# A change to a kernel

A Trainium2 kernel in Tile. Each change is traced through the code before it is run; then its result is given, and at the end why.

## The inputs

From the reference program:

~~~python
D_MODEL = 1024
BATCH = 1
SEQ = 128
DEPTH = 2
DEC_BATCH = 1
DEC_SEQ = 512
PAST_LEN = 128
GRID_W = 64
EPS = 1e-6
MLA_HEADS = 8
MLA_NOPE = 64
MLA_ROPE = 32
MLA_QK = MLA_NOPE + MLA_ROPE
MLA_V = 64
MLA_Q_RANK = 384
MLA_KV_RANK = 256
MLA_WIDTH = MLA_HEADS * MLA_V
ROPE_THETA = 10000.0
ATTN_BLOCK = 128
GDN_HEADS = 4
GDN_DK = 128
GDN_DV = 128
GDN_KW = GDN_HEADS * GDN_DK
GDN_VW = GDN_HEADS * GDN_DV
GDN_CHUNK = 64
CONV_W = 5
CM_GROUPS = 4
CM_CHUNK = 128
CM_WIDTH = 512
CM_GW = CM_WIDTH // CM_GROUPS
N_BRANCH = 3
BRANCH_W = 512
SPLIT_SIZES = (MLA_Q_RANK, MLA_KV_RANK, MLA_ROPE, MLA_WIDTH,
               2 * GDN_KW + GDN_VW, 2 * GDN_HEADS, 2 * GDN_HEADS, GDN_VW,
               CM_WIDTH, CM_WIDTH, CM_WIDTH, N_BRANCH * D_MODEL)
D_IN = sum(SPLIT_SIZES)
kernel_name = "hybrid_mla_gdn_chunkmlp_prefix_diffusion_step"
~~~

The reference program's inputs, by name, type and shape:

~~~text
x_prompt: float32 [1, 128, 1024]
x_sample: float32 [1, 512, 1024]
cache_ckv: float32 [1, 2, 128, 256]
cache_krope: float32 [1, 2, 128, 32]
state_gdn: float32 [1, 2, 2, 4, 128, 128]
c: float32 [1, 1024]
c_ctx: float32 [1024]
norm_g: float32 [2, 1024]
w_mod: float32 [2, 1024, 3072]
b_mod: float32 [2, 3072]
w_in: float32 [2, 1024, 7856]
q_a_norm: float32 [2, 384]
w_uq: float32 [2, 384, 768]
kv_a_norm: float32 [2, 256]
w_ukv: float32 [2, 256, 1024]
q_norm: float32 [2, 96]
k_norm: float32 [2, 96]
conv_w: float32 [2, 5, 1536]
a_log: float32 [2, 2, 4]
dt_bias: float32 [2, 2, 4]
gdn_onorm: float32 [2, 128]
cm_ln_g: float32 [2, 512]
cm_ln_b: float32 [2, 512]
w_s: float32 [2, 4, 128, 128]
b_s: float32 [2, 4, 128]
w_branch: float32 [2, 3, 512, 1024]
w_o: float32 [2, 1024, 1024]
~~~

## The kernel

This version passes the check below. Parts that the changes do not touch are left out, as marked.

~~~python
from contextlib import ExitStack
import concourse.bass as bass
import concourse.tile as tile
from concourse import mybir
from concourse._compat import with_exitstack
F32 = mybir.dt.float32
F32R = mybir.dt.float32r
I32 = mybir.dt.int32
AF = mybir.ActivationFunctionType
ALU = mybir.AluOpType
AX = mybir.AxisListType
PSUM = bass.MemoryType.PSUM
P = 128
NT = 640
NL = 512
HF = 320
KM = 8
DEPTH = 2
NB = {"G": 13, "V": 3, "qkv": 8, "C": 5, "D": 6, "ld": 1, "th": 3, "iv": 8, "Q": 8, "R": 12, "raw": 3, "hi": 3, "lo": 3}
EPS = 1e-6
HP = 100000
QK_SCALE = 96.0 ** -0.5
GELU_C = 0.7978845608028654
GELU_A = 0.044715
B_CQ, B_CKV, B_ZA, B_QKV, B_ZB, B_CU, B_CV, B_ZC, B_GL = 0, 3, 5, 9, 21, 25, 29, 33, 37
BLOCK_COLS = (
# ... lines 27 to 30 left out
    + [2736 + 128 * j for j in range(4)]
    + [3248 + 128 * j for j in range(4)]
    + [3760 + 128 * j for j in range(4)]
    + [4272 + 128 * j for j in range(4)]
    + [4784 + 128 * j for j in range(24)]
)
class Kern:
    pass
@with_exitstack
def trunk_kernel(ctx: ExitStack, tc: tile.TileContext, a, o, depth=DEPTH, dump=None):
    nc = tc.nc
    V, S, G, PE = nc.vector, nc.scalar, nc.gpsimd, nc.tensor
    const = ctx.enter_context(tc.tile_pool(name="const", bufs=1))
    lay = ctx.enter_context(tc.tile_pool(name="lay", bufs=2))
    sb = ctx.enter_context(tc.tile_pool(name="sb", bufs=2))
    ps = ctx.enter_context(tc.tile_pool(name="ps", bufs=2, space=PSUM))
    uid = [0]
    def T(shape, tag, dt=F32, bufs=None, pool=None):
        uid[0] += 1
        kw = {} if bufs is None else {"bufs": bufs}
        return (pool or sb).tile(shape, dt, tag=tag, name=f"{tag}_{uid[0]}", **kw)
    def pdense():
        return T([P, 512], "dn", pool=ps, bufs=2)
    def p1():
        return T([P, 512], "mm", pool=ps, bufs=2)
    def p2():
        return T([P, 1024], "p2", pool=ps, bufs=2)
    def X(tag, shape, dt=F32):
        return T(shape, tag, dt, bufs=NB[tag])
    def rsqrt(v, y, w):
        V.tensor_scalar(w.bitcast(I32), v.bitcast(I32), 1, None, ALU.logical_shift_right)
        V.tensor_scalar(y.bitcast(I32), w.bitcast(I32), -1.0, float(0x5F3759DF), ALU.mult, ALU.add)
        for _ in range(3):
            V.tensor_tensor(w, v, y, ALU.mult)
            V.scalar_tensor_tensor(w, w, -0.5, y, ALU.mult, ALU.mult)
            V.scalar_tensor_tensor(y, w, 1.5, y, ALU.add, ALU.mult)
        return y
    def R(shape):
        return X("R", shape)
    def dbg(name, t):
        if dump and name in dump:
            nc.sync.dma_start(dump[name], t)
    def cload(name, shape):
        t = T(shape, "c_" + name, pool=const)
        nc.sync.dma_start(t, a[name])
        return t
    cc = cload("cc", [P, KM, 2])
    ident = cload("ident", [P, P])
    dram = ctx.enter_context(tc.tile_pool(name="dram", bufs=1, space=bass.MemoryType.DRAM))
    xt = [None] * KM
    xsrc = [a["xT"][:, k, :] for k in range(KM)]
    masks = T([P, 2, P], "c_masks", pool=const)
    LE, GE = range(2)
    ones = T([P, P], "c_ones", pool=const)
    V.memset(ones, 1.0)
    strict = T([P, 2, P], "c_strict", F32R, pool=const)
    m01 = T([P, 2], "c_m01", pool=const)
    halves = T([P, 2], "c_halves", pool=const)
    i16 = T([P, 16], "c_i16", pool=const)
    msk16 = T([P, 32], "c_msk16", pool=const)
    cos = T([P, 6, 32], "c_cos", pool=const)
    sin = T([P, 6, 32], "c_sin", pool=const)
    ropeT = T([P, NT], "c_ropeT", pool=const)
    s32 = T([P, KM, 32], "c_s32", pool=const)
    V.memset(s32, 0.0)
    cth = T([P, KM, 2], "c_cth", pool=const)
    S.activation(cth, cc, AF.Tanh, scale=0.5)
    V.scalar_tensor_tensor(cth, cth, 1.0, cc, ALU.add, ALU.mult)
    V.tensor_scalar(s32[:, :, 0:2], cth, 0.5, None, ALU.mult)
    def wload(src):
        w = X("raw", [P, 512])
        nc.sync.dma_start(w[:, 0 : src.shape[1]], src)
        return w
    def split_w(w, hi, lo):
        S.copy(hi, w)
        V.tensor_tensor(lo, w, hi, ALU.subtract)
    def wsplit(src, m=P):
        n = src.shape[1]
        w, hi, lo = wload(src), X("hi", [P, 512], F32R), X("lo", [P, 512], F32R)
        with tc.high_priority(HP):
            split_w(w[:, 0:n], hi[:, 0:n], lo[:, 0:n])
        return [(hi[:, c : c + m], lo[:, c : c + m]) for c in range(0, n, m)]
    def mm3(out, ah, al, bh, bl, start, stop):
        PE.matmul(out, ah, bh, start=start, stop=False)
        PE.matmul(out, ah, bl, start=False, stop=False)
        PE.matmul(out, al, bh, start=False, stop=stop)
    def dense(wk, xh, xl, evac, m=P):
        for hf in range(2):
            acc = pdense()
            cs = slice(hf * HF, hf * HF + HF)
            for k, (wh, wl) in enumerate(wk):
                mm3(acc[0:m, 0:HF], wh, wl, xh[k][:, cs], xl[k][:, cs], k == 0, k == len(wk) - 1)
            with tc.high_priority(HP):
                evac(acc[0:m, 0:HF], hf * HF, hf * HF + HF)
    def dense_side(blocks):
        acc = []
        for n in range(len(blocks)):
            if n == 0:
                acc.append((pdense(), pdense()))
            else:
                p_ = p2()
                acc.append((p_[:, 0:512], p_[:, 512:1024]))
        def run(xh, xl):
            for k in range(KM):
                for (wk, m, evac), ac in zip(blocks, acc):
                    for hf in range(2):
                        cs = slice(hf * HF, hf * HF + HF)
                        mm3(ac[hf][0:m, 0:HF], wk[k][0], wk[k][1], xh[k][:, cs], xl[k][:, cs], k == 0, k == KM - 1)
            for (wk, m, evac), ac in zip(blocks, acc):
                with tc.high_priority(HP):
                    for hf in range(2):
                        evac(ac[hf][0:m, 0:HF], hf * HF, hf * HF + HF)
        return run
    class Mod:
        def __init__(self, l):
            self.l = l
            self.bm = T([P, 24], "bmod", pool=lay)
            nc.sync.dma_start(self.bm, a["b_mod"][l])
            self.ng = T([P, KM], "normg", pool=lay)
            nc.sync.dma_start(self.ng, a["norm_g"][l])
            self.raw = T([P, 24, 2], "mod", pool=lay)
            self.sc = T([P, KM, 2], "scale", pool=lay)
            self.gate = T([P, KM, 2], "gate", pool=lay)
        def groups(self, gs, psum=p2):
            acc = psum()
            for k in range(KM):
                if k and k % 2 == 0:
                    yield
                for i, g in enumerate(gs):
                    w = X("G", [P, 512])
                    nc.sync.dma_start(w, a["w_mod"][self.l, g, k])
                    for h in range(2):
                        q = 2 * i + h
                        PE.matmul(acc[32 * q : 32 * q + 32, 0:256], s32[:, k, :], w[:, 256 * h : 256 * h + 256], start=(k == 0), stop=(k == KM - 1), tile_position=(0, 32 * q))
            rows = T([P, 256], "mrow", bufs=1)
            V.tensor_copy(rows, acc[:, 0:256])
            pm = p1()
            for b in range(2):
                PE.transpose(pm[:, b * P : (b + 1) * P], rows[:, b * P : (b + 1) * P], ident)
            for i, g in enumerate(gs):
                tiles = slice(4 * g, 4 * g + 4)
                m = self.raw[:, tiles, :]
                bc = lambda v: v.unsqueeze(2).broadcast_to([P, 4, 2])
                bm = bc(self.bm[:, tiles]).rearrange("p (h b) c -> p h b c", b=2)
                src = pm[:, 0:256].rearrange("p (b i h c) -> p i h b c", b=2, i=2, h=2)[:, i, :, :, 0:2]
                V.tensor_tensor(m.rearrange("p (h b) c -> p h b c", b=2), src, bm, ALU.add)
                ks = slice(4 * (g % 2), 4 * (g % 2) + 4)
                if g // 2 == 1:
                    V.scalar_tensor_tensor(self.sc[:, ks, :], m, 1.0, bc(self.ng[:, ks]), ALU.add, ALU.mult)
                if g // 2 == 2:
                    V.tensor_scalar(self.gate[:, ks, :], m, 0.25, None, ALU.mult)
            yield
    STREAMS = ((0, NL, 0), (NL, NT, 1))
    def norm_add(k):
        if k == 0:
            nsum[0] = X("C", [P, NT])
        sq = nsum[0] if k == 0 else X("C", [P, NT])
        S.activation(sq, xt[k], AF.Square)
        if 0 < k < KM - 1:
            V.tensor_tensor(nsum[0], nsum[0], sq, ALU.add)
        return sq
    def norm_end(sq):
        pn = p2()
        for n, s_ in enumerate((nsum[0], sq)):
# ... lines 195 to 208 left out
    def make_h(rs, md, k):
        n = X("qkv", [P, NT])
        hi = T([P, NT], f"hh{k}", F32R, bufs=1)
        lo = T([P, NT], f"hl{k}", F32R, bufs=1)
        for c0, c1, s in STREAMS:
            cs, shift = slice(c0, c1), md.raw[:, k, s : s + 1]
            V.scalar_tensor_tensor(n[:, cs], xt[k][:, cs], md.sc[:, k, s : s + 1], rs[:, cs], ALU.mult, ALU.mult)
            S.activation(hi[:, cs], n[:, cs], AF.Identity, bias=shift)
            V.scalar_tensor_tensor(lo[:, cs], n[:, cs], shift, hi[:, cs], ALU.add, ALU.subtract)
        return hi, lo
    def tanh2(psrc, tag="th"):
        t = X("th", [P, HF])
        S.activation(t, psrc, AF.Tanh, scale=0.5)
        return t
    def split2(f):
        hi = X("qkv", [P, NT], F32R)
        S.copy(hi, f)
        lo = X("qkv", [P, NT], F32R)
        V.tensor_tensor(lo, f, hi, ALU.subtract)
        return hi, lo
    def spill(t):
        uid[0] += 1
        d_ = dram.tile([P, NT], F32, tag=f"sp{uid[0]}", name=f"sp{uid[0]}")
        nc.sync.dma_start(d_, t)
        return d_
    mods = []
    nsum = [None]
    def first_weights(l):
        return wsplit(a["w_small"][l], 48), wsplit(a["w_in"][l, B_QKV, 0]) + wsplit(a["w_in"][l, B_QKV, 1])
    def layer(l, md, hh, hl, fill, early):
        K = Kern()
        def lvec(name, shape, src=None):
            t = T(shape, "l_" + name, pool=lay)
            nc.sync.dma_start(t, a[name][l] if src is None else src)
            return t
        def win(b, evac):
            dense(wsplit(a["w_in"][l, b, 0]) + wsplit(a["w_in"][l, b, 1]), hh, hl, evac)
        convw = lvec("conv_w", [P, 12, 5])
        onorm = lvec("gdn_onorm", [P, 1])
        def conv_buf():
            buf = X("C", [P, NT + 8])
            G.memset(buf[:, 0:2], 0.0)
            G.memset(buf[:, 514:518], 0.0)
            G.memset(buf[:, 646:648], 0.0)
            def evac(acc, c0, c1):
                if c0 == 0:
                    S.copy(buf[:, 2:322], acc)
                else:
                    S.copy(buf[:, 322:514], acc[:, 0:192])
                    S.copy(buf[:, 518:646], acc[:, 192:320])
            return buf, evac
        def conv_silu(j, buf, outs):
            cv = X("C", [P, 644])
            S.activation(cv, buf[:, 0:644], AF.Copy, scale=convw[:, j, 0:1])
            for w in range(1, 5):
                V.scalar_tensor_tensor(cv, buf[:, w : w + 644], convw[:, j, w : w + 1], cv, ALU.mult, ALU.add)
            th = X("C", [P, 644])
            S.activation(th, cv, AF.Tanh, scale=0.5)
            V.scalar_tensor_tensor(outs[0], th[:, 0:512], 1.0, cv[:, 0:512], ALU.add, ALU.mult)
            V.scalar_tensor_tensor(outs[1], th[:, 516:644], 1.0, cv[:, 516:644], ALU.add, ALU.mult)
        smallT = X("C", [48, NT])
        begun, ev_q = conv_buf()
        ws, wq = early or first_weights(l)
        dense_side([(ws, 48, lambda acc, c0, c1: V.tensor_copy(smallT[:, c0:c1], acc)), (wq, P, ev_q)])(hh, hl)
        if l == 0:
            late_constants()
        pt = p1()
        for t in range(5):
            PE.transpose(pt[:, 48 * t : 48 * t + 48], smallT[:, t * P : (t + 1) * P], ident[0:48, 0:48])
        tok = T([P, 5, 48], "tok", bufs=1)
        V.tensor_copy(tok, pt[:, 0:240].rearrange("p (a b) -> p a b", b=48))
        nc.sync.dma_start(o["new_krope"][l], tok[:, 4, 0:32])
        alog = lvec("a_log", [P, 8], a["a_log"][l].partition_broadcast(P))
        dtb = lvec("dt_bias", [P, 8], a["dt_bias"][l].partition_broadcast(P))
        nea = T([P, 8], "nea", bufs=1)
        S.activation(nea, alog, AF.Exp)
        V.tensor_scalar(nea, nea, -1.0, None, ALU.mult)
        bc58 = lambda v: v.unsqueeze(1).broadcast_to([P, 5, 8])
        xa = T([P, 5, 8], "g_xa", bufs=1)
        V.tensor_tensor(xa, tok[:, :, 32:40], bc58(dtb), ALU.add)
        ya = T([P, 5, 8], "g_ya", bufs=1)
        S.activation(ya, xa, AF.Abs)
        S.activation(ya, ya, AF.Exp, scale=-1.0)
# ... lines 292 to 297 left out
        acc = T([P, 5, 8], "g_acc", bufs=1)
# ... lines 299 to 322 left out
        E = T([P, 5, 5, 8], "g_E", bufs=1)
# ... lines 324 to 329 left out
        def qkv_head(h, begun=()):
            out = []
            for n, j in enumerate((h, 4 + h, 8 + h)):
                t = X("qkv", [P, 5, P])
                if n < len(begun):
                    buf = begun[n]
                else:
                    buf, evac = conv_buf()
                    win(B_QKV + j, evac)
                conv_silu(j, buf, (t[:, 0:4, :], t[:, 4, :]))
                out.append(t)
            return out
        def gdn_head(h, qT, kT, vT):
# ... lines 343 to 395 left out
            Y = inverse(Bc, br2)
# ... lines 397 to 400 left out
                dbg(f"Yb{l}", Y[1])
            vn = [X("V", [P, 5, P]), X("V", [P, 5, P])]
            z = X("V", [P, 5, P])
            st = []
            for d in range(2):
                s0 = T([P, P], "Q", bufs=NB["Q"])
                nc.sync.dma_start(s0, a["state"][l, d, h])
                st.append(s0)
            zdone = [0] * 5
            def vnew(d, t, rp):
                pvn = p1()
                PE.matmul(pvn[:, 0:P], Y[d][:, t, :], rp, start=True, stop=True)
                vs = None
                if t != (3, 0)[d]:
                    vs = X("Q", [P, P])
                    S.activation(vs, pvn[:, 0:P], AF.Copy, scale=res[:, d, t : t + 1])
                S.activation(vn[d][:, t, :], pvn[:, 0:P], AF.Copy, scale=br2[:, d, t : t + 1])
                return vs
            def att_out(t, acc_z):
                po = p1()
                PE.matmul(po[:, 0:P], at[0][:, t, :], vn[0][:, t, :], start=True, stop=False)
                PE.matmul(po[:, 0:P], at[1][:, t, :], vn[1][:, t, :], start=False, stop=True)
                if acc_z:
                    V.tensor_tensor(z[:, t, :], po[:, 0:P], z[:, t, :], ALU.add)
                else:
                    V.tensor_copy(z[:, t, :], po[:, 0:P])
            for d in range(2):
                vs = vnew(d, 4, vt[:, 4, :])
                pc = p1()
                PE.matmul(pc[:, 0:P], kt_[:, 4, :], vs, start=True, stop=True)
                sc_ = T([P, P], "Q", bufs=NB["Q"])
                S.copy(sc_, pc[:, 0:P])
                nc.sync.dma_start(o["new_state"][l, d, h], sc_)
            att_out(4, False)
            for step in range(4):
                for d in range(2):
                    t = step if d == 0 else 3 - step
                    col = 4 * d + h
                    pks = p1()
                    PE.matmul(pks[:, 0:P], kT[:, t, :], st[d], start=True, stop=True)
                    PE.matmul(pks[:, P : 2 * P], qT[:, t, :], st[d], start=True, stop=True)
                    rp = T([P, P], "Q", bufs=NB["Q"])
                    V.scalar_tensor_tensor(rp, pks[:, 0:P], nE[:, d, t, col : col + 1], vt[:, t, :], ALU.mult, ALU.add)
# ... lines 444 to 480 left out
        def inverse(B, br2):
# ... lines 482 to 492 left out
            MIR = [16 * (j // 16) + 15 - j % 16 for j in range(32)]
# ... lines 494 to 509 left out
            LT = X("iv", [P, 5, 32])
# ... lines 511 to 535 left out
            Y = [X("G", [P, 5, P]), X("G", [P, 5, P])]
            for d in range(2):
                G.memset(Y[d], 0.0)
            YT = X("iv", [P, 5, 64])
# ... lines 540 to 593 left out
        def silu_block(b, tag):
            zt = X(tag, [P, NT])
            def evac(acc, c0, c1):
                th = tanh2(acc)
                V.scalar_tensor_tensor(zt[:, c0:c1], th, 1.0, acc, ALU.add, ALU.mult)
            win(b, evac)
            return zt
        def gelu_block(b, tag):
            gt_ = T([P, NT], tag, bufs=1)
            def evac(acc, c0, c1):
                q_ = X("th", [P, HF])
                S.activation(q_, acc, AF.Square)
                V.scalar_tensor_tensor(q_, q_, 1.0 / GELU_A, acc, ALU.add, ALU.mult)
                S.activation(q_, q_, AF.Tanh, scale=GELU_C * GELU_A)
                V.scalar_tensor_tensor(gt_[:, c0:c1], q_, 1.0, acc, ALU.add, ALU.mult)
            win(b, evac)
            return gt_
        heads = [qkv_head(0, [begun]), qkv_head(1)]
        gd = [gdn_head(0, *heads[0])]
        next(gd[0])
        gd.append(gdn_head(1, *heads[1]))
        next(gd[1])
        next(gd[0])
        next(gd[0], None)
        gv = [gelu_block(B_CV + q, f"ya{q}") for q in range(4)]
        heads.append(qkv_head(2))
        gd.append(gdn_head(2, *heads[2]))
        next(gd[2])
        next(gd[1])
        next(gd[1], None)
        with tc.high_priority(HP):
            vnt = []
            mv = T([P, 5, 2], "mv", bufs=1)
            for t in range(5):
                pt = pdense()
                for q in range(4):
                    PE.transpose(pt[:, q * P : (q + 1) * P], gv[q][:, t * P : (t + 1) * P], ident)
# ... lines 631 to 634 left out
                S.copy(vx, pt)
                vnt.append(vx)
            lv = R([P, 5])
            V.tensor_scalar(lv, mv[:, :, 1], 4.0 * EPS, None, ALU.add)
# ... lines 639 to 641 left out
        cu = [gelu_block(B_CU + q, f"ya{4 + q}") for q in range(4)]
        heads.append(qkv_head(3))
        gd.append(gdn_head(3, *heads[3]))
        next(gd[3])
        next(gd[2])
        next(gd[2], None)
        brC = []
        wsT = X("C", [P, 4, P])
        nc.sync.dma_start(wsT, a["w_sT"][l])
        bsb = X("C", [P, 512])
        nc.sync.dma_start(bsb, a["b_s"][l].partition_broadcast(P))
        lng = lvec("cm_ln_g", [P, 4])
        lnb = lvec("cm_ln_b", [P, 4])
        prs = pdense()
        PE.matmul(prs, ones, wsT.rearrange("p a b -> p (a b)"), start=True, stop=True)
        b2 = X("C", [P, 4, P])
        for q in range(4):
            V.scalar_tensor_tensor(b2[:, q, :], prs[:, q * P : (q + 1) * P], lnb[:, q : q + 1], bsb[:, q * P : (q + 1) * P], ALU.mult, ALU.add)
        lngh = T([P, 4], "lngh", bufs=1)
        V.tensor_scalar(b2, b2, 0.5, None, ALU.mult)
# ... lines 662 to 678 left out
        left = [0]
        def mod_fill():
            if fill:
                next(fill[0])
                left[0] = (left[0] + 1) % 4
                if left[0] == 0:
                    fill.pop(0)
        def branch(n, brs):
            bh, bl = [], []
            for q, f in enumerate(brs):
                if n == 0:
                    mod_fill()
                if n < 2:
                    u = X("ld", [P, NT])
                    nc.sync.dma_start(u, f)
                    f = silu_block((B_ZA, B_ZB)[n] + q, "C")
                    V.tensor_tensor(f, f, u, ALU.mult)
                hi, lo = split2(f)
                bh.append(hi)
                bl.append(lo)
            for m in range(KM):
                if n == 0:
                    mod_fill()
                ga = {}
                def ev1(acc, c0, c1):
                    ga[c0] = X("th", [P, HF])
                    S.activation(ga[c0], acc, AF.Tanh, scale=0.5)
# ... lines 706 to 710 left out
                def ev2(acc, c0, c1):
                    if first:
                        V.scalar_tensor_tensor(y[:, c0:c1], ga[c0], 1.0, acc, ALU.add, ALU.mult)
                    else:
                        V.scalar_tensor_tensor(ga[c0], ga[c0], 1.0, acc, ALU.add, ALU.mult)
                        V.tensor_tensor(y[:, c0:c1], y[:, c0:c1], ga[c0], ALU.add)
# ... lines 717 to 741 left out
                def evac(acc, c0, c1):
                    S.activation(hi[:, c0:c1], acc, AF.Copy, scale=norm[:, j : j + 1])
                    V.scalar_tensor_tensor(lo[:, c0:c1], acc, norm[:, j : j + 1], hi[:, c0:c1], ALU.mult, ALU.subtract)
                    S.activation(sq[:, c0:c1], acc, AF.Square)
                    if tag == "ckv" and c0:
                        S.copy(ckvc[:, j, :], acc[:, 192:320])
# ... lines 748 to 770 left out
        V.tensor_scalar(rkv2, rkv2, 1.0 / 96, None, ALU.mult)
        pt = p1()
        cks = T([P, 2, P], "iv", bufs=NB["iv"])
        for j in range(2):
            V.tensor_scalar(cks[:, j, :], ckvc[:, j, :], kva[:, j : j + 1], None, ALU.mult)
            PE.transpose(pt[:, j * P : (j + 1) * P], cks[:, j, :], ident)
        nck = T([P, 256], "iv", bufs=NB["iv"])
        V.tensor_scalar(nck, pt[:, 0:256], rkv[:, 4:5], None, ALU.mult)
        nc.sync.dma_start(o["new_ckv"][l], nck)
        cch = T([P, 2, P], "iv", bufs=NB["iv"])
        nc.sync.dma_start(cch, a["cache_ckvT"][l])
        cchh = T([P, 2, P], "iv", F32R, bufs=NB["iv"])
        cchl = T([P, 2, P], "iv", F32R, bufs=NB["iv"])
        for j in range(2):
            S.copy(cchh[:, j, :], cch[:, j, :])
            V.tensor_tensor(cchl[:, j, :], cch[:, j, :], cchh[:, j, :], ALU.subtract)
        krt = T([P, 6, 32], "krt", bufs=1)
        V.tensor_copy(krt[:, 0:5, :], tok[:, :, 0:32])
        nc.sync.dma_start(krt[:, 5, :], a["cache_krope"][l])
        ksq = T([P, 6, 32], "ksq", bufs=1)
        V.tensor_tensor(ksq, krt, krt, ALU.mult)
        ssr = T([P, 6], "ssr", bufs=1)
        V.tensor_reduce(ssr, ksq, AX.X, ALU.add)
        V.tensor_scalar(ssr, ssr, 1.0 / 96, EPS, ALU.mult, ALU.add)
        krot = T([P, 6, 32], "krot", bufs=1)
        kv4 = krt.rearrange("p t (a b c) -> p (t a) b c", a=2, b=2)
        ko4 = ksq.rearrange("p t (a b c) -> p (t a) b c", a=2, b=2)
        V.tensor_tensor(krot, krt, kcos, ALU.mult)
        s4 = ksin.rearrange("p t (a b c) -> p (t a) b c", a=2, b=2)
        V.tensor_tensor(ko4[:, :, 0, :], kv4[:, :, 1, :], s4[:, :, 0, :], ALU.mult)
        V.tensor_tensor(ko4[:, :, 1, :], kv4[:, :, 0, :], s4[:, :, 1, :], ALU.mult)
        V.tensor_tensor(krot, krot, ksq, ALU.add)
        brA = []
        def awsplit(src, n):
            w, hi, lo = X("G", [P, 576]), X("G", [P, 576], F32R), X("G", [P, 576], F32R)
            nc.sync.dma_start(w[:, 0:n], src)
            split_w(w[:, 0:n], hi[:, 0:n], lo[:, 0:n])
            return hi, lo
        class Pair:
            pass
        h2 = lambda p_: p_.rearrange("p (a b) -> p a b", b=512)[:, :, 0:HF]
        n2 = lambda t_: t_.rearrange("p (a b) -> p a b", b=HF)
        def prep(hp, pr):
            pr.qT = []
            ss = R([P, 2, 5])
            sq = [X("G", [P, NT]), X("G", [P, NT])]
            for j in range(2):
                wuh, wul = awsplit(a["w_uq"][l, 2 * hp + j], 384)
                pq = p2()
                for hf in range(2):
# ... lines 821 to 884 left out
            for j in range(2):
# ... lines 886 to 892 left out
                kT = X("G", [P, NT])
                S.copy(kT, ptk[:, 0:640])
                S.copy(pr.kTc[:, j, :], ptk[:, 640:768])
                pr.kT.append(kT)
            yield
        def softmax(src, n, pr, j, t, out):
            with tc.high_priority(HP):
                mx = T([P, 1], "mx1", bufs=3)
                V.tensor_reduce(mx, src, AX.X, ALU.max)
                sc_ = pr.scl[:, j, t : t + 1]
                V.scalar_tensor_tensor(mx, mx, -1.0, sc_, ALU.mult, ALU.mult)
                ls = T([P, 1], "ls1", bufs=3)
                S.activation(out, src, AF.Exp, scale=sc_, bias=mx[:, 0:1], accum_out=ls[:, 0:1])
                V.reciprocal(ls, ls)
                V.tensor_scalar(out, out, ls[:, 0:1], None, ALU.mult)
        def latent_tile(pr, qt):
            qs = slice(qt * P, (qt + 1) * P)
            PT = []
# ... lines 911 to 947 left out
        for _ in prep(0, pairs[0]):
            pass
        for hp in range(4):
# ... lines 951 to 963 left out
        for k in range(KM):
# ... lines 965 to 967 left out
            V.tensor_tensor(lo_, yacc[k], hi_, ALU.subtract)
            yh.append(hi_)
            yl.append(lo_)
        last = l == depth - 1
        for m in range(KM):
            wk = wsplit(a["w_o"][l, m, 0]) + wsplit(a["w_o"][l, m, 1])
            xo = X("ld", [P, NT])
            nc.sync.dma_start(xo, xsrc[m])
            xn = T([P, NT], f"ya{m}", bufs=1)
            def evac(acc, c0, c1):
                cuts = ((0, c1, 0),) if c0 == 0 else ((c0, NL, 0), (NL, c1, 1))
                for b0, b1, s in cuts:
                    V.scalar_tensor_tensor(xn[:, b0:b1], acc[:, b0 - c0 : b1 - c0], md.gate[:, m, s : s + 1], xo[:, b0:b1], ALU.mult, ALU.add)
            dense(wk, yh, yl, evac)
            if last:
                nc.sync.dma_start(o["y"][:, m, :], xn)
            else:
                xt[m] = xn
                xsrc[m] = spill(xn)
                sq = norm_add(m)
        return None if last else sq
    for k in range(KM):
        xt[k] = T([P, NT], f"ya{k}", bufs=1)
        nc.sync.dma_start(xt[k], a["xT"][:, k, :])
    mods.append(Mod(0))
    def mod_groups(l, gs):
        yield from mods[l].groups(gs)
    def late_constants():
        for name, t in (("masks", masks), ("m01", m01), ("halves", halves), ("i16", i16), ("msk16", msk16), ("cos", cos), ("sin", sin), ("ropeT", ropeT)):
            nc.sync.dma_start(t, a[name])
        sload = X("G", [P, 2, P])
        nc.sync.dma_start(sload, a["strict"])
        S.copy(strict, sload)
        mods.extend(Mod(l) for l in range(1, depth))
    for k in range(KM):
        sq = norm_add(k)
    hs = []
    for half in range(2):
        if half:
            early = first_weights(0)
        for n, _ in enumerate(mods[0].groups((half, 2 + half))):
            if half == 0 and n == 1:
                rs = norm_end(sq)
        hs += [make_h(rs, mods[0], k) for k in range(4 * half, 4 * half + 4)]
    for l in range(depth):
        fill = [] if l else [mod_groups(0, (4, 5))]
        if l + 1 < depth:
            fill += [mod_groups(l + 1, (g, 2 + g)) for g in range(2)]
        sq = layer(l, mods[l], [h[0] for h in hs], [h[1] for h in hs], fill, early if l == 0 else None)
        if l + 1 < depth:
            rs = norm_end(sq)
            for _ in mods[l + 1].groups((4, 5), p1):
                pass
            hs = [make_h(rs, mods[l + 1], k) for k in range(KM)]
def shape_constants(np):
    p = np.arange(128)
    f = lambda x: np.ascontiguousarray(x, dtype=np.float32)
    le = p[:, None] <= p[None, :]
    masks = np.stack([le, le.T], 1)
    strict = np.stack([p[:, None] > p[None, :], p[:, None] < p[None, :]], 1)
    low = (p % 32) < 16
    m01 = np.stack([low, ~low], 1)
    i16 = (p[:, None] % 16) == np.arange(16)[None, :]
    c32 = np.arange(32)
    msk16 = low[:, None] ^ (c32 < 16)[None, :]
    inv = np.float32(10000.0) ** (-np.arange(8, dtype=np.float32) / np.float32(8))
    tok = np.arange(512)
    ang = np.stack([(tok // 64).astype(np.float32)[:, None] * inv, (tok % 64).astype(np.float32)[:, None] * inv], 1)
    cs, sn = np.cos(ang), np.sin(ang)
    cos = np.stack([cs, cs], 2).reshape(4, 128, 32)
    sin = np.stack([-sn, sn], 2).reshape(4, 128, 32)
    ropeT = np.concatenate([np.ones((64, 640))] + [np.concatenate([t.reshape(512, 32).T, np.full((32, 128), v)], 1) for t, v in ((cos, 1.0), (sin, 0.0))], 0)
    cos = np.concatenate([cos, np.ones((2, 128, 32))], 0).transpose(1, 0, 2)
    sin = np.concatenate([sin, np.zeros((2, 128, 32))], 0).transpose(1, 0, 2)
    return {"ident": f(np.eye(128)), "masks": f(masks), "strict": f(strict), "m01": f(m01), "halves": f((p[:, None] < 64) == np.array([True, False])), "i16": f(i16), "msk16": f(msk16),
            "cos": f(cos), "sin": f(sin), "ropeT": f(ropeT)}
def lay_out(np, x):
    f = np.ascontiguousarray
    L = DEPTH
    A = {k: np.asarray(v) for k, v in x.items()}
# ... lines 1048 to 1082 left out
OUTS = {"y": (128, 8, 640), "new_ckv": (2, 128, 256), "new_krope": (2, 128, 32), "new_state": (2, 2, 4, 128, 128)}
def kernel(**inputs):
# ... lines 1085 to 1089 left out
    a = {k: nc.dram_tensor(f"in_{k}", v.shape, mybir.dt.from_np(v.dtype), kind="ExternalInput").ap() for k, v in arrays.items()}
    o = {k: nc.dram_tensor(f"out_{k}", s, F32, kind="ExternalOutput").ap() for k, s in OUTS.items()}
# ... lines 1092 to 1103 left out
~~~

## The check

Each version is built for the chip and then run in the instruction-level simulator with its race detector on. The run must end, and the outputs must be finite and agree with the reference within bounds. A version can fail by a data race, a semaphore race, a deadlock, NaN or inf, wrong values, a read of memory that it has not written, or a refusal by the build. The simulator fills memory that was never written with NaN and refuses most reads of bytes that still belong to an earlier tile. Tile gives a tile its slot at its first write; tiles of one tag take their slots in the order in which the code first writes them, while other ready work may be reordered; a deadlock over slots is found when the kernel is built. The race detector takes semaphore waits and drains, with what follows from them, as order. Queue order serves between TensorE's matmuls and transposes, except in the row-tile case below; on another engine it does not order a compute instruction's write after an earlier compute instruction's read, whatever the distance. It also counts as data races, when nothing orders them, two engines on one PSUM bank and 32-partition quadrant, reads included; two matmuls from different row tiles of one tiling mode into one bank and quadrant; and two Pool instructions in which different Q7 cores both read or both write the same 16 partitions, the cores being counted from each operand's start partition. A wait on an engine's compute instruction covers its earlier compute instructions. Most reads of SBUF or PSUM bytes last written under another tensor's name are refused, padding included.

## Change 1, to the kernel above

~~~diff
--- before.py
+++ after.py
@@ -34,12 +34,285 @@
     + [4272 + 128 * j for j in range(4)]
     + [4784 + 128 * j for j in range(24)]
 )
+ENG = {"V": "vector", "S": "scalar", "G": "gpsimd", "PE": "tensor", "SP": "sync"}
+TAIL = {"V": 80, "S": 95, "G": 60}
+HOP = {"V": 60, "S": 60, "G": 100, "PE": 60, "SP": 60}
+SLACK = 150
+ISSUE = 55
+DMA_LAG, DMA_RATE = 1900, 250.0
+class Op:
+    __slots__ = ("n", "eng", "meth", "args", "kw", "prio", "preds", "succs", "need", "tiles", "first", "ready", "occ", "lat", "end", "left", "ins", "ld")
+class Recorder:
+    def __init__(self, tc):
+        self.tc, self.ops, self.off = tc, [], 0
+        self.acc = {}
+        self.tag = {}
+        self.users = {}
+        self.boxes = {}
+        self.rows = {}
+    def engine(self, e):
+        return RecEngine(self, e)
+    def hp(self):
+        return RecHigh(self)
+    def tile(self, t, tag, psum, shape, bufs):
+        nm = t.tensor.name
+        self.tag[nm] = (tag, psum, bufs)
+        row = 1
+        for n in shape[1:]:
+            row *= n
+        self.rows[nm] = row
+        return t
+    def box(self, ap):
+        t = ap.tensor
+        key = (t.name, ap.offset, str(ap.ap))
+        b = self.boxes.get(key)
+        if b is None:
+            dims = [tuple(x) for x in ap.ap]
+            (ps, pc), free = dims[0], dims[1:]
+            row = self.rows[t.name]
+            p0, o = divmod(ap.offset, row)
+            offs = [o]
+            for st, ct in free:
+                if ct > 1 and st:
+                    offs = [x + st * i for x in offs for i in range(ct)]
+            m = 0
+            if self.tag[t.name][1]:
+                for x in {x // 512 for x in offs}:
+                    m |= 1 << x
+                b = (0, P, m)
+            else:
+                for x in offs:
+                    m |= 1 << x
+                b = (p0, p0 + (pc if ps else 1), m)
+            self.boxes[key] = b
+        return b
+    def add(self, eng, meth, args, kw):
+        op = Op()
+        op.n, op.eng, op.meth, op.args, op.kw = len(self.ops), eng, meth, args, kw
+        op.prio = op.n - self.off
+        op.preds, op.succs, op.tiles = set(), [], []
+        outs, ins = [], []
+        for i, x in enumerate(args):
+            if isinstance(x, bass.AP):
+                (outs if i == 0 else ins).append(x)
+        for k, x in kw.items():
+            if isinstance(x, bass.AP):
+                (outs if k == "accum_out" else ins).append(x)
+        for w, aps in ((False, ins), (True, outs)):
+            for ap in aps:
+                nm = ap.tensor.name
+                if nm not in self.tag:
+                    continue
+                p0, p1, m = self.box(ap)
+                lst = self.acc.setdefault(nm, [])
+                keep = []
+                for a_ in lst:
+                    q, qw, q0, q1, qm = a_
+                    hit = (w or qw) and q0 < p1 and p0 < q1 and (m & qm)
+                    if hit and not (eng == "PE" and q.eng == "PE" and w and qw) and q is not op:
+                        op.preds.add(q.n)
+                    if not (w and p0 <= q0 and q1 <= p1 and (qm & ~m) == 0 and q is not op and q.eng != "SP"):
+                        keep.append(a_)
+                keep.append((op, w, p0, p1, m))
+                self.acc[nm] = keep
+                u = self.users.setdefault(nm, [])
+                if not u or u[-1] is not op:
+                    u.append(op)
+                if nm not in op.tiles:
+                    op.tiles.append(nm)
+        self.cost(op, outs, ins)
+        self.ops.append(op)
+    def cost(self, op, outs, ins):
+        size = lambda x: x.free_size() if callable(x.free_size) else x.free_size
+        e = op.eng
+        op.ld = 0
+        if e == "SP":
+            big = max((x.nbytes() if callable(x.nbytes) else x.nbytes) for x in outs + ins)
+            op.occ, op.lat = ISSUE, big / DMA_RATE
+        elif e == "PE":
+            n = size(outs[0])
+            if op.meth == "transpose":
+                op.ld, op.occ = 107, max(n / 2.4, 64) + 2
+            elif ins[0].dtype == F32R:
+                op.ld, op.occ = 107, n / 2.4 + 13
+            else:
+                rows = ins[0].ap[0][1]
+                op.ld, op.occ = (107, 4 * n / 2.4 + 4) if rows > 64 else (40, 4 * n / 2.4 + 4)
+                if rows > 64:
+                    op.occ = max(op.occ, 120)
+            op.lat = op.occ + 180
+        else:
+            n = max(size(x) for x in outs[:1] + ins[:1])
+            ps = any(self.tag.get(x.tensor.name, ("", False, 0))[1] for x in outs + ins)
+            if e == "V":
+                quick = op.meth in ("tensor_scalar", "tensor_copy", "memset") and not ps
+                d = max(160, 150 + (0.63 if quick else 1.05 * (1 if not ps else 1.0)) * n)
+                if op.meth == "reciprocal":
+                    d = max(160, 150 + 2 * n)
+            elif e == "S":
+                d = max(230, 165 + 0.88 * n) + (190 if "accum_out" in op.kw else 0)
+            else:
+                d = 200 + 1.2 * n
+            op.occ, op.lat = d - TAIL[e], d
+    def plan(self):
+        import heapq
+        ops = self.ops
+        for op in ops:
+            for p in op.preds:
+                ops[p].succs.append(op)
+            op.left, op.ready, op.end = len(op.preds), 0.0, None
+            op.first = []
+        order, free, nxt, last = {}, {}, {}, {}
+        for nm, u in self.users.items():
+            tag, psum, bufs = self.tag[nm]
+            op0 = u[0]
+            op0.first.append(nm)
+            order.setdefault(tag, []).append((op0.n, nm))
+            free.setdefault(tag, [(0.0, None)] * bufs)
+            last[nm] = len(u)
+        pos = {}
+        for tag, l in order.items():
+            l.sort()
+            nxt[tag] = 0
+            for i, (_, nm) in enumerate(l):
+                pos[nm] = i
+        avail = {e: [] for e in ENG}
+        blocked = {}
+        busy = {e: 0.0 for e in ENG}
+        ev = []
+        seq = [0]
+        def post(t, kind, x):
+            seq[0] += 1
+            heapq.heappush(ev, (t, seq[0], kind, x))
+        pe = {"ld": 0.0, "mm": 0.0, "prev": 0.0}
+        dma_free = [0.0]
+        out = []
+        self.slotdeps = []
+        self.reads = {}
+        def slots_ok(op, t):
+            for nm in op.first:
+                tag = self.tag[nm][0]
+                if nxt[tag] != pos[nm] or not any(f[0] <= t for f in free[tag]):
+                    return tag
+            return None
+        def finish(op, start, t):
+            out.append(op)
+            for nm in op.first:
+                tag = self.tag[nm][0]
+                fl = free[tag]
+                i = min((i for i in range(len(fl)) if fl[i][0] <= t), key=lambda i: fl[i][0])
+                f = fl.pop(i)
+                if f[1] is not None:
+                    self.slotdeps.append((op, f[1]))
+                nxt[tag] += 1
+                for b in blocked.pop(tag, ()):
+                    post(t, "rdy", b)
+            for nm in op.tiles:
+                last[nm] -= 1
+                if last[nm] == 0:
+                    tag = self.tag[nm][0]
+                    te = max(x.end for x in self.users[nm]) + 60
+                    free[tag].append((te, nm))
+                    post(te, "slot", tag)
+            for s_ in op.succs:
+                s_.left -= 1
+                lag = 0.0
+                if s_.eng != op.eng or op.eng == "SP":
+                    lag = HOP[s_.eng] + (SLACK if s_.eng == "PE" else 0)
+                elif op.eng == "PE":
+                    lag = -180.0
+                s_.ready = max(s_.ready, op.end + lag)
+                if s_.left == 0:
+                    post(s_.ready, "rdy", s_)
+        def dispatch(e, t):
+            h = avail[e]
+            if busy[e] > t:
+                return
+            while h:
+                _, _, op = heapq.heappop(h)
+                tag = slots_ok(op, t)
+                if tag is not None:
+                    blocked.setdefault(tag, []).append(op)
+                    continue
+                if e == "PE":
+                    ld0 = max(pe["ld"], pe["prev"], t if op.ready > pe["prev"] else 0.0)
+                    ld1 = ld0 + op.ld
+                    mm0 = max(ld1, pe["mm"])
+                    pe["ld"], pe["prev"], pe["mm"] = ld1, mm0, mm0 + op.occ
+                    op.end = mm0 + op.lat
+                    busy[e] = mm0
+                elif e == "SP":
+                    s0 = max(t, dma_free[0])
+                    dma_free[0] = s0 + op.lat
+                    op.end = max(s0 + op.lat, t) + DMA_LAG
+                    busy[e] = t + op.occ
+                else:
+                    op.end = t + op.lat
+                    busy[e] = t + op.occ
+                finish(op, t, t)
+                post(busy[e], "eng", e)
+                return
+        for op in ops:
+            if op.left == 0:
+                post(0.0, "rdy", op)
+        while ev:
+            t = ev[0][0]
+            touched = set()
+            while ev and ev[0][0] <= t:
+                _, _, kind, x = heapq.heappop(ev)
+                if kind == "rdy":
+                    heapq.heappush(avail[x.eng], (x.prio, x.n, x))
+                    touched.add(x.eng)
+                elif kind == "eng":
+                    touched.add(x)
+                else:
+                    for b in blocked.pop(x, ()):
+                        heapq.heappush(avail[b.eng], (b.prio, b.n, b))
+                        touched.add(b.eng)
+            for e in touched:
+                dispatch(e, t)
+        assert len(out) == len(ops), (len(out), len(ops), {k: len(v) for k, v in blocked.items()})
+        self.total = max(op.end for op in out)
+        return out
+    def issue(self):
+        out = self.plan()
+        self.rank = {op.n: i for i, op in enumerate(out)}
+        nc = self.tc.nc
+        deps = {}
+        for op, nm in self.slotdeps:
+            deps.setdefault(op.n, []).append(nm)
+        no_sync = mybir.DependencyInfo(mybir.DependencyClass.Sync, mybir.DependencyReason.DATA)
+        with self.tc.manual_schedule():
+            for op in out:
+                op.ins = getattr(getattr(nc, ENG[op.eng]), op.meth)(*op.args, **op.kw)
+        for op in out:
+            for nm in deps.get(op.n, ()):
+                lastof = {}
+                for u in self.users[nm]:
+                    if u.eng not in lastof or self.rank[u.n] > self.rank[lastof[u.eng].n]:
+                        lastof[u.eng] = u
+                for u in lastof.values():
+                    if u.eng != op.eng:
+                        self.tc.add_manual_dep(op.ins.ins, u.ins.ins.name, no_sync, reason="slot")
+class RecEngine:
+    def __init__(self, rec, e):
+        self.rec, self.e = rec, e
+    def __getattr__(self, meth):
+        return lambda *args, **kw: self.rec.add(self.e, meth, args, kw)
+class RecHigh:
+    def __init__(self, rec):
+        self.rec = rec
+    def __enter__(self):
+        self.rec.off += HP
+    def __exit__(self, *x):
+        self.rec.off -= HP
 class Kern:
     pass
 @with_exitstack
 def trunk_kernel(ctx: ExitStack, tc: tile.TileContext, a, o, depth=DEPTH, dump=None):
     nc = tc.nc
-    V, S, G, PE = nc.vector, nc.scalar, nc.gpsimd, nc.tensor
+    rec = Recorder(tc)
+    V, S, G, PE, SY = (rec.engine(e) for e in ("V", "S", "G", "PE", "SP"))
     const = ctx.enter_context(tc.tile_pool(name="const", bufs=1))
     lay = ctx.enter_context(tc.tile_pool(name="lay", bufs=2))
     sb = ctx.enter_context(tc.tile_pool(name="sb", bufs=2))
@@ -48,7 +321,8 @@
     def T(shape, tag, dt=F32, bufs=None, pool=None):
         uid[0] += 1
         kw = {} if bufs is None else {"bufs": bufs}
-        return (pool or sb).tile(shape, dt, tag=tag, name=f"{tag}_{uid[0]}", **kw)
+        t = (pool or sb).tile(shape, dt, tag=tag, name=f"{tag}_{uid[0]}", **kw)
+        return rec.tile(t, tag, pool is ps, shape, bufs or (2 if pool is lay or pool is None else 1))
     def pdense():
         return T([P, 512], "dn", pool=ps, bufs=2)
     def p1():
@@ -69,10 +343,10 @@
         return X("R", shape)
     def dbg(name, t):
         if dump and name in dump:
-            nc.sync.dma_start(dump[name], t)
+            SY.dma_start(dump[name], t)
     def cload(name, shape):
         t = T(shape, "c_" + name, pool=const)
-        nc.sync.dma_start(t, a[name])
+        SY.dma_start(t, a[name])
         return t
     cc = cload("cc", [P, KM, 2])
     ident = cload("ident", [P, P])
@@ -99,7 +373,7 @@
     V.tensor_scalar(s32[:, :, 0:2], cth, 0.5, None, ALU.mult)
     def wload(src):
         w = X("raw", [P, 512])
-        nc.sync.dma_start(w[:, 0 : src.shape[1]], src)
+        SY.dma_start(w[:, 0 : src.shape[1]], src)
         return w
     def split_w(w, hi, lo):
         S.copy(hi, w)
@@ -107,7 +381,7 @@
     def wsplit(src, m=P):
         n = src.shape[1]
         w, hi, lo = wload(src), X("hi", [P, 512], F32R), X("lo", [P, 512], F32R)
-        with tc.high_priority(HP):
+        with rec.hp():
             split_w(w[:, 0:n], hi[:, 0:n], lo[:, 0:n])
         return [(hi[:, c : c + m], lo[:, c : c + m]) for c in range(0, n, m)]
     def mm3(out, ah, al, bh, bl, start, stop):
@@ -120,7 +394,7 @@
             cs = slice(hf * HF, hf * HF + HF)
             for k, (wh, wl) in enumerate(wk):
                 mm3(acc[0:m, 0:HF], wh, wl, xh[k][:, cs], xl[k][:, cs], k == 0, k == len(wk) - 1)
-            with tc.high_priority(HP):
+            with rec.hp():
                 evac(acc[0:m, 0:HF], hf * HF, hf * HF + HF)
     def dense_side(blocks):
         acc = []
@@ -137,7 +411,7 @@
                         cs = slice(hf * HF, hf * HF + HF)
                         mm3(ac[hf][0:m, 0:HF], wk[k][0], wk[k][1], xh[k][:, cs], xl[k][:, cs], k == 0, k == KM - 1)
             for (wk, m, evac), ac in zip(blocks, acc):
-                with tc.high_priority(HP):
+                with rec.hp():
                     for hf in range(2):
                         evac(ac[hf][0:m, 0:HF], hf * HF, hf * HF + HF)
         return run
@@ -145,9 +419,9 @@
         def __init__(self, l):
             self.l = l
             self.bm = T([P, 24], "bmod", pool=lay)
-            nc.sync.dma_start(self.bm, a["b_mod"][l])
+            SY.dma_start(self.bm, a["b_mod"][l])
             self.ng = T([P, KM], "normg", pool=lay)
-            nc.sync.dma_start(self.ng, a["norm_g"][l])
+            SY.dma_start(self.ng, a["norm_g"][l])
             self.raw = T([P, 24, 2], "mod", pool=lay)
             self.sc = T([P, KM, 2], "scale", pool=lay)
             self.gate = T([P, KM, 2], "gate", pool=lay)
@@ -158,7 +432,7 @@
                     yield
                 for i, g in enumerate(gs):
                     w = X("G", [P, 512])
-                    nc.sync.dma_start(w, a["w_mod"][self.l, g, k])
+                    SY.dma_start(w, a["w_mod"][self.l, g, k])
                     for h in range(2):
                         q = 2 * i + h
                         PE.matmul(acc[32 * q : 32 * q + 32, 0:256], s32[:, k, :], w[:, 256 * h : 256 * h + 256], start=(k == 0), stop=(k == KM - 1), tile_position=(0, 32 * q))
@@ -229,7 +503,8 @@
     def spill(t):
         uid[0] += 1
         d_ = dram.tile([P, NT], F32, tag=f"sp{uid[0]}", name=f"sp{uid[0]}")
-        nc.sync.dma_start(d_, t)
+        rec.tile(d_, f"sp{uid[0]}", False, [P, NT], 1)
+        SY.dma_start(d_, t)
         return d_
     mods = []
     nsum = [None]
@@ -239,7 +514,7 @@
         K = Kern()
         def lvec(name, shape, src=None):
             t = T(shape, "l_" + name, pool=lay)
-            nc.sync.dma_start(t, a[name][l] if src is None else src)
+            SY.dma_start(t, a[name][l] if src is None else src)
             return t
         def win(b, evac):
             dense(wsplit(a["w_in"][l, b, 0]) + wsplit(a["w_in"][l, b, 1]), hh, hl, evac)
@@ -277,7 +552,7 @@
             PE.transpose(pt[:, 48 * t : 48 * t + 48], smallT[:, t * P : (t + 1) * P], ident[0:48, 0:48])
         tok = T([P, 5, 48], "tok", bufs=1)
         V.tensor_copy(tok, pt[:, 0:240].rearrange("p (a b) -> p a b", b=48))
-        nc.sync.dma_start(o["new_krope"][l], tok[:, 4, 0:32])
+        SY.dma_start(o["new_krope"][l], tok[:, 4, 0:32])
         alog = lvec("a_log", [P, 8], a["a_log"][l].partition_broadcast(P))
         dtb = lvec("dt_bias", [P, 8], a["dt_bias"][l].partition_broadcast(P))
         nea = T([P, 8], "nea", bufs=1)
@@ -404,7 +679,7 @@
             st = []
             for d in range(2):
                 s0 = T([P, P], "Q", bufs=NB["Q"])
-                nc.sync.dma_start(s0, a["state"][l, d, h])
+                SY.dma_start(s0, a["state"][l, d, h])
                 st.append(s0)
             zdone = [0] * 5
             def vnew(d, t, rp):
@@ -430,7 +705,7 @@
                 PE.matmul(pc[:, 0:P], kt_[:, 4, :], vs, start=True, stop=True)
                 sc_ = T([P, P], "Q", bufs=NB["Q"])
                 S.copy(sc_, pc[:, 0:P])
-                nc.sync.dma_start(o["new_state"][l, d, h], sc_)
+                SY.dma_start(o["new_state"][l, d, h], sc_)
             att_out(4, False)
             for step in range(4):
                 for d in range(2):
@@ -621,7 +896,7 @@
         next(gd[2])
         next(gd[1])
         next(gd[1], None)
-        with tc.high_priority(HP):
+        with rec.hp():
             vnt = []
             mv = T([P, 5, 2], "mv", bufs=1)
             for t in range(5):
@@ -647,9 +922,9 @@
         next(gd[2], None)
         brC = []
         wsT = X("C", [P, 4, P])
-        nc.sync.dma_start(wsT, a["w_sT"][l])
+        SY.dma_start(wsT, a["w_sT"][l])
         bsb = X("C", [P, 512])
-        nc.sync.dma_start(bsb, a["b_s"][l].partition_broadcast(P))
+        SY.dma_start(bsb, a["b_s"][l].partition_broadcast(P))
         lng = lvec("cm_ln_g", [P, 4])
         lnb = lvec("cm_ln_b", [P, 4])
         prs = pdense()
@@ -690,7 +965,7 @@
                     mod_fill()
                 if n < 2:
                     u = X("ld", [P, NT])
-                    nc.sync.dma_start(u, f)
+                    SY.dma_start(u, f)
                     f = silu_block((B_ZA, B_ZB)[n] + q, "C")
                     V.tensor_tensor(f, f, u, ALU.mult)
                 hi, lo = split2(f)
@@ -776,9 +1051,9 @@
             PE.transpose(pt[:, j * P : (j + 1) * P], cks[:, j, :], ident)
         nck = T([P, 256], "iv", bufs=NB["iv"])
         V.tensor_scalar(nck, pt[:, 0:256], rkv[:, 4:5], None, ALU.mult)
-        nc.sync.dma_start(o["new_ckv"][l], nck)
+        SY.dma_start(o["new_ckv"][l], nck)
         cch = T([P, 2, P], "iv", bufs=NB["iv"])
-        nc.sync.dma_start(cch, a["cache_ckvT"][l])
+        SY.dma_start(cch, a["cache_ckvT"][l])
         cchh = T([P, 2, P], "iv", F32R, bufs=NB["iv"])
         cchl = T([P, 2, P], "iv", F32R, bufs=NB["iv"])
         for j in range(2):
@@ -786,7 +1061,7 @@
             V.tensor_tensor(cchl[:, j, :], cch[:, j, :], cchh[:, j, :], ALU.subtract)
         krt = T([P, 6, 32], "krt", bufs=1)
         V.tensor_copy(krt[:, 0:5, :], tok[:, :, 0:32])
-        nc.sync.dma_start(krt[:, 5, :], a["cache_krope"][l])
+        SY.dma_start(krt[:, 5, :], a["cache_krope"][l])
         ksq = T([P, 6, 32], "ksq", bufs=1)
         V.tensor_tensor(ksq, krt, krt, ALU.mult)
         ssr = T([P, 6], "ssr", bufs=1)
@@ -803,7 +1078,7 @@
         brA = []
         def awsplit(src, n):
             w, hi, lo = X("G", [P, 576]), X("G", [P, 576], F32R), X("G", [P, 576], F32R)
-            nc.sync.dma_start(w[:, 0:n], src)
+            SY.dma_start(w[:, 0:n], src)
             split_w(w[:, 0:n], hi[:, 0:n], lo[:, 0:n])
             return hi, lo
         class Pair:
@@ -896,7 +1171,7 @@
                 pr.kT.append(kT)
             yield
         def softmax(src, n, pr, j, t, out):
-            with tc.high_priority(HP):
+            with rec.hp():
                 mx = T([P, 1], "mx1", bufs=3)
                 V.tensor_reduce(mx, src, AX.X, ALU.max)
                 sc_ = pr.scl[:, j, t : t + 1]
@@ -972,7 +1247,7 @@
         for m in range(KM):
             wk = wsplit(a["w_o"][l, m, 0]) + wsplit(a["w_o"][l, m, 1])
             xo = X("ld", [P, NT])
-            nc.sync.dma_start(xo, xsrc[m])
+            SY.dma_start(xo, xsrc[m])
             xn = T([P, NT], f"ya{m}", bufs=1)
             def evac(acc, c0, c1):
                 cuts = ((0, c1, 0),) if c0 == 0 else ((c0, NL, 0), (NL, c1, 1))
@@ -980,7 +1255,7 @@
                     V.scalar_tensor_tensor(xn[:, b0:b1], acc[:, b0 - c0 : b1 - c0], md.gate[:, m, s : s + 1], xo[:, b0:b1], ALU.mult, ALU.add)
             dense(wk, yh, yl, evac)
             if last:
-                nc.sync.dma_start(o["y"][:, m, :], xn)
+                SY.dma_start(o["y"][:, m, :], xn)
             else:
                 xt[m] = xn
                 xsrc[m] = spill(xn)
@@ -988,15 +1263,15 @@
         return None if last else sq
     for k in range(KM):
         xt[k] = T([P, NT], f"ya{k}", bufs=1)
-        nc.sync.dma_start(xt[k], a["xT"][:, k, :])
+        SY.dma_start(xt[k], a["xT"][:, k, :])
     mods.append(Mod(0))
     def mod_groups(l, gs):
         yield from mods[l].groups(gs)
     def late_constants():
         for name, t in (("masks", masks), ("m01", m01), ("halves", halves), ("i16", i16), ("msk16", msk16), ("cos", cos), ("sin", sin), ("ropeT", ropeT)):
-            nc.sync.dma_start(t, a[name])
+            SY.dma_start(t, a[name])
         sload = X("G", [P, 2, P])
-        nc.sync.dma_start(sload, a["strict"])
+        SY.dma_start(sload, a["strict"])
         S.copy(strict, sload)
         mods.extend(Mod(l) for l in range(1, depth))
     for k in range(KM):
@@ -1019,6 +1294,7 @@
             for _ in mods[l + 1].groups((4, 5), p1):
                 pass
             hs = [make_h(rs, mods[l + 1], k) for k in range(KM)]
+    rec.issue()
 def shape_constants(np):
     p = np.arange(128)
     f = lambda x: np.ascontiguousarray(x, dtype=np.float32)
~~~

### Trace

1. The diff, in order.
- New constants and `Op`/`Recorder`: every engine call is stored, given predecessors by `add`, timed by `cost`, ordered by `plan`, emitted by `issue`. This touches all tags and PSUM banks.
- `V, S, G, PE` become recorders and `SY` is added. `T` registers each tile with its tag and `bufs`.
- `nc.sync.dma_start` becomes `SY.dma_start` in dbg, cload, wload, Mod, groups, spill, lvec, new_krope, state, new_state, chunk MLP, branch, new_ckv, cache, awsplit, w_o, y, xT and late constants.
- `tc.high_priority(HP)` becomes `rec.hp()` in five places.
- `spill` registers its DRAM tile with one buffer.
- `rec.issue()` comes last in the kernel body.

2. Registration in `T`. `bufs or (2 if pool is lay or pool is None else 1)`: `lay` and `sb` have bufs=2 and `const` has bufs=1. The `ps` callers all pass bufs=2. PSUM use is dn 2 x 1 bank, mm 2 x 1 and p2 2 x 2, eight in all, unchanged. The counts agree with the pools.

3. `box`. For an SBUF tile `[P, 5, P]` the row is 640, and `vn[1][:, 3, :]` has offset 384, so its mask has bits 384..511. Another `t` has disjoint bits, so no false predecessor arises. For PSUM the result is `(0, P, m)` with one bit per 512 elements, so two column ranges of one bank always hit. A bitcast to I32 keeps the element size, so the element arithmetic holds. The box is sound.

4. `spill` followed by `xo`. The spill writes `d_` on SP, and layer 1 reads `xsrc[m]`, the same tensor name, which `rec.tile` put in `tag`. Read after write gives `op.preds.add(q.n)`. The Trainium skill says DMAs on one queue are not ordered in completion. The predecessor fixes only emission order, and Tile tracks the DRAM tile for its semaphore. No fault shows here.

5. Priority. `op.prio = op.n - self.off` with off = 100000 puts evacuations ahead. In `dispatch` the heap is popped by `(prio, n)`, but only among operations whose `left` is 0. The order of two operations on one engine is therefore guaranteed only by a predecessor or, for the first users of one tag's tiles, by the slot order. Question: which predecessors exist between matmuls into one accumulator?

6. The lines are `hit and not (eng == "PE" and q.eng == "PE" and w and qw) and q is not op`. Two matmuls writing one PSUM tile are both PE and both writes, so no predecessor is added. PE never reads PSUM, so no PE-to-PE edge exists anywhere. The branch `elif op.eng == "PE": lag = -180.0` is never used.

7. Pruning in the same loop: a covering write drops an earlier access unless that one is from SP. The second matmul covers the first, so the first leaves `acc[nm]` with no edge from the second. The evacuation afterwards depends on the last matmul alone. Within an accumulation chain, neither the starting matmul nor the middle ones are tied to the reader.

8. Slots. `op0 = u[0]; op0.first.append(nm)` puts the slot demand only on the first recorded user. `slots_ok` on a later matmul loops over an empty `first` and returns None. That matmul can be dispatched with no slot held for its tile. When the first matmul is blocked, `continue` pops the next ready operation, which may be the second of the same chain. Steps 6 to 8 leave chain order to chance. The question is whether the printed code makes the second matmul ready first.

9. `att_out` is such a case:
`PE.matmul(po[:, 0:P], at[0][:, t, :], vn[0][:, t, :], start=True, stop=False)`
`PE.matmul(po[:, 0:P], at[1][:, t, :], vn[1][:, t, :], start=False, stop=True)`.
The loop has `t = step if d == 0 else 3 - step`.
- Step 0: d=0 gives t=0, d=1 gives t=3, so `vn[1][:, 3, :]` is made here.
- Step 1: t=1 and t=2, so `vn[1][:, 2, :]` is made here.
- Step 2: t=2 for d=0, so `vn[0][:, 2, :]` is made here.
- Step 3: t=3 for d=0, so `vn[0][:, 3, :]` is made here.
The direct calls for t = 0..3 are among left-out lines of `gdn_head`. As long as they come after the `vn` writes, their place does not matter to readiness, because the recorder takes predecessors from the operands' earlier accesses.

10. For t=3 the second matmul is ready after step 0 and the first only after step 3. For t=2 these are steps 1 and 2. Question: could PE be so full of smaller-numbered work that the second matmul waits anyway? Steps 1 to 3 are a serial chain: pks on PE, `rp` on V, pvn on PE, `vs` and `vn` on S, then the state. Each hop costs hundreds of ns, plus SLACK 150 into PE, while a 128-column fp32 matmul occupies about 217 ns. PE has openings in the chain, and the ready att_out matmul has a smaller number than the dense blocks recorded after it. It is picked. The early issue follows from the plan.

11. Consequence in values. In emission order, `start=False` on t=3 comes first, onto whatever bits the bank has. `start=True` later clears the bits over the bank and overwrites, as the Trainium skill's PSUM page states. By step 7 the V evacuation may even precede the `start=True` matmul. On a chip one direction's contribution to `z` is lost, and z feeds `y`.

12. Consequence in slots. `issue` emits in `out` order under `manual_schedule`. Tile gives `po` its slot at its first emitted write, now the `start=False` matmul. Tag "mm" has two slots:
- after step 0, po(t=3) takes one and stays live until its `start=True` matmul after step 3;
- after step 1, po(t=2) takes the other and stays live until its `start=True` matmul in step 2.
Step 2 for d=0 first needs `pks = p1()`, then `pvn = p1()`, both of tag "mm". No slot is left. po(t=2) is freed only after a matmul on `vn[0][:, 2, :]`, which needs this pvn, which needs this pks. The cycle is closed. The plan does not see it because its own count gave neither po a slot.

13. Whether `slotdeps` break the cycle: they add waits of the first recorded user on the users of the tile last in its planned slot. They only add edges. The plan's `assert len(out) == len(ops)` can hold while the real slots cannot. Other heads overlapping use the same two slots, which adds pressure.

14. Other accumulators. `dense` has the same hole: if the k=0 start matmul is blocked on "dn", its `ah, bl` sibling goes first. `groups` writes by column tile with start at k=0, and its k=1 matmul can pass likewise. On a chip these would give wrong values. They depend on timing, while step 9 is fixed by dataflow.

15. Weighing. SBUF boxes, spill edges and pool counts hold. PE accumulation has no recorded order, and `att_out` for t=2 and t=3 reverses by dataflow. Two early `po` tiles fill "mm" before the chain that must complete them, which the slot allocator meets while building. Wrong sums rank second, if the build gets past the slots. The forecast is a deadlock over the PSUM slots.

Verdict before the run: it deadlocks (chance of passing: 13 in 100).

### Result

The version deadlocked.

~~~text
DeadlockException: Deadlock detected!
Tile C_195_263 (needed by I-4242, InstMemset from kernel.py::287) is waiting for a slot of tag 'C' of pool 'sb' (bufs=5); all of that tag's slots are held by C_116_184, C_147_215, C_159_227, C_171_239, C_183_251.
Tile krt_3136_3204 (needed by I-4296, InstDMACopy from kernel.py::287) is waiting for a slot of tag 'krt' of pool 'sb' (bufs=1); all of that tag's slots are held by krt_1064_1132.
If the tiles on a line above must be live at the same time, raise bufs= for their tag or give some of them another tag.
  line 1368, in kernel: with tile.TileContext(nc) as tc:
~~~

## Trying a fix

Step 8 found it: I-4242, a memset of C_195_263, and I-4296, the DMA into krt_3136_3204, behave as later users passing the unplaced first user. Every user must follow `u[0]`. The PE write exemption of steps 6 and 7 must go too, since it leaves accumulation unordered.

~~~diff
--- before.py
+++ after.py
@@ -110,5 +110,5 @@
                     q, qw, q0, q1, qm = a_
                     hit = (w or qw) and q0 < p1 and p0 < q1 and (m & qm)
-                    if hit and not (eng == "PE" and q.eng == "PE" and w and qw) and q is not op:
+                    if hit and q is not op:
                         op.preds.add(q.n)
                     if not (w and p0 <= q0 and q1 <= p1 and (qm & ~m) == 0 and q is not op and q.eng != "SP"):
@@ -117,4 +117,6 @@
                 self.acc[nm] = keep
                 u = self.users.setdefault(nm, [])
+                if u and u[0] is not op:
+                    op.preds.add(u[0].n)
                 if not u or u[-1] is not op:
                     u.append(op)
~~~

No use of a tile can now be emitted before the operation that claims its planned slot, and matmuls into one bank keep their recorded order, so readers follow whole sums. The added edges all point backwards, so they form no cycle. The risks are that the stricter plan cannot place every operation within the buffer counts, or that a race over same-engine slot reuse, skipped by `issue`, now shows. Both seem less likely than a pass. Chance of passing: 66 in 100.

The patched version passed the check.

The run confirms that the two edits together end the deadlock; neither was tested alone, and the patched version was not run on a chip. The patch cures the fault but adds more order than needed: disjoint fills now wait in the plan, the `krt` DMA behind the copy from `tok`. "Every user must follow `u[0]`" is too strong: `slots_ok` and `finish` could instead charge whichever user is dispatched first.

## Why change 1 failed

The deciding rule is that Tile gives a tile its slot at its first emitted write, while the plan charges the first recorded user. The two part wherever a later user can be dispatched first. In the reported tags that is a tile filled by disjoint writes, as in `conv_buf`, since `add` links only overlapping accesses. Tile's slot rule and the recorder's code together give this. Before the change Tile chose the order and the slots together, so no second count could disagree.

On a chip. The build stops while the instructions are being ordered, so no program exists and nothing reaches a chip.

The trace in hindsight. The forecast named the right outcome by the wrong place. Step 8 found the mechanism (an empty `first` returns None) but took it only to matmuls; `conv_buf` and `krt` were missed. Step 15's "Two early `po` tiles fill "mm"" is not the stop reported: the message names `C`, with five slots, and `krt`, with one, and no `mm`. Step 12's "The cycle is closed" was not shown, and steps 9, 10 and 12 rested on left-out `att_out` calls and a guess that PE would pick that matmul. That nothing orders the matmuls of one chain (steps 6 and 7) follows from the printed code; the reversals of steps 11 and 14 are possible under it, but no run showed them. The patched version orders these matmuls, through `if hit and q is not op`.

To carry over. When a change adds a planner that counts slots itself, check that the user it charges for each tile is the one dispatched first, especially where a tile is filled by several disjoint writes without predecessors.
